# Whole-layer fp32 block kernel (macaron FFN, dilated attention plus RG-LRU mixer, per-layer-embedding gate) with hi/lo float32r matmuls and a planned weight stream

A Trainium2 kernel in Tile, reviewed for correctness before it was run.

## The reference

~~~python
import jax, jax.numpy as jnp
from jax import lax
import numpy as np
D_MODEL = 2048
BATCH = 1
SEQ = 256
DEPTH = 1
HEAD_DIM = 128
N_KV_HEADS = 4
DILATED_PATTERNS = ((128, 1), (512, 4), (2048, 16))
N_PATTERNS = len(DILATED_PATTERNS)
N_Q_HEADS = N_KV_HEADS * N_PATTERNS
Q_WIDTH = N_Q_HEADS * HEAD_DIM
KV_WIDTH = N_KV_HEADS * HEAD_DIM
ATTN_OUT_WIDTH = N_KV_HEADS * HEAD_DIM
ROT_DIMS = HEAD_DIM // 4
ROPE_THETA = 500000.0
LRU_WIDTH = D_MODEL - ATTN_OUT_WIDTH
LRU_BLOCK_WIDTH = 128
LRU_BLOCKS = LRU_WIDTH // LRU_BLOCK_WIDTH
CONV_WIDTH = 4
LRU_C = 8.0
IN_PROJ_WIDTH = Q_WIDTH + 2 * KV_WIDTH + 2 * LRU_WIDTH
D_FF = 256 * ((8 * D_MODEL // 3 + 255) // 256)
D_PLE = 256
LN_EPS = 1e-5
DEEPNORM_ALPHA = (2.0 * DEPTH) ** 0.25
DEEPNORM_BETA = (8.0 * DEPTH) ** -0.25
kernel_name = 'hybrid_rglru_dilated_attn_macaron_deepnorm'
def layer_norm(x, g, b):
    xf = x.astype(jnp.float32)
    mu = xf.mean(-1, keepdims=True)
    var = jnp.square(xf - mu).mean(-1, keepdims=True)
    y = (xf - mu) * lax.rsqrt(var + LN_EPS)
    return (y * g.astype(jnp.float32) + b.astype(jnp.float32)).astype(x.dtype)
def swiglu(x, w_gate, w_up, w_down):
    return (jax.nn.silu(x @ w_gate) * (x @ w_up)) @ w_down
def partial_rotary(t, positions):
    half = ROT_DIMS // 2
    inv_freq = jnp.power(jnp.float32(ROPE_THETA), -jnp.arange(half, dtype=jnp.float32) * (2.0 / ROT_DIMS))
    ang = positions.astype(jnp.float32)[:, None, :, None] * inv_freq
    cos = jnp.cos(ang).astype(t.dtype)
    sin = jnp.sin(ang).astype(t.dtype)
    t1 = t[..., :half]
    t2 = t[..., half:ROT_DIMS]
    return jnp.concatenate([t1 * cos - t2 * sin, t2 * cos + t1 * sin, t[..., ROT_DIMS:]], axis=-1)
def dilated_window_attention(q, k, v, window, dilation):
    b, h, s, dh = q.shape
    span = window // dilation
    blk = span
    sub_len = s // dilation
    pad = (-sub_len) % blk
    nb = (sub_len + pad) // blk
    def to_blocks(t):
        t = t.reshape(b, h, sub_len, dilation, dh).swapaxes(2, 3)
        t = jnp.pad(t, ((0, 0), (0, 0), (0, 0), (0, pad), (0, 0)))
        return t.reshape(b, h, dilation, nb, blk, dh)
    def with_prev(t):
        prev = jnp.pad(t, ((0, 0), (0, 0), (0, 0), (1, 0), (0, 0), (0, 0)))[:, :, :, :-1]
        return jnp.concatenate([prev, t], axis=4)
    qb = to_blocks(q)
    kw = with_prev(to_blocks(k))
    vw = with_prev(to_blocks(v))
    scores = jnp.einsum('bhrnqe,bhrnke->bhrnqk', qb, kw,
                        preferred_element_type=jnp.float32) * (dh ** -0.5)
    qi = jnp.arange(blk)[:, None]
    ki = jnp.arange(2 * blk)[None, :]
    dist = qi + blk - ki
    band = (dist >= 0) & (dist <= span)
    not_first = (jnp.arange(nb) > 0)[:, None, None]
    mask = band[None] & (not_first | (ki >= blk)[None])
    scores = jnp.where(mask, scores, -jnp.inf)
    m = scores.max(-1, keepdims=True)
    e = jnp.exp(scores - m)
    den = e.sum(-1, keepdims=True)
    out = jnp.einsum('bhrnqk,bhrnke->bhrnqe', e, vw.astype(jnp.float32)) / den
    lse = (m + jnp.log(den))[..., 0]
    out = out.reshape(b, h, dilation, nb * blk, dh)[:, :, :, :sub_len].swapaxes(2, 3).reshape(b, h, s, dh)
    lse = lse.reshape(b, h, dilation, nb * blk)[..., :sub_len].swapaxes(2, 3).reshape(b, h, s)
    return out, lse
def rg_lru_branch(xb, yb, conv_w, conv_b, w_rgate, b_rgate, w_igate, b_igate, lam):
    b, s, c = xb.shape
    xc = lax.conv_general_dilated(xb, conv_w[:, None, :], window_strides=(1,),
                                  padding=((CONV_WIDTH - 1, 0),),
                                  dimension_numbers=('NWC', 'WIO', 'NWC'),
                                  feature_group_count=c) + conv_b
    xh = xc.reshape(b, s, LRU_BLOCKS, LRU_BLOCK_WIDTH)
    r = jax.nn.sigmoid(jnp.einsum('bsgi,gij->bsgj', xh, w_rgate).reshape(b, s, c) + b_rgate)
    i = jax.nn.sigmoid(jnp.einsum('bsgi,gij->bsgj', xh, w_igate).reshape(b, s, c) + b_igate)
    log_a = -LRU_C * jax.nn.softplus(-lam.astype(jnp.float32)) * r.astype(jnp.float32)
    a = jnp.exp(log_a)
    u = jnp.sqrt(-jnp.expm1(2.0 * log_a)) * (i * xc).astype(jnp.float32)
    def combine(left, right):
        a1, b1 = left
        a2, b2 = right
        return a1 * a2, a2 * b1 + b2
    _, hseq = lax.associative_scan(combine, (a, u), axis=1)
    return hseq.astype(xb.dtype) * jax.nn.gelu(yb)
def hybrid_mixer(h, positions, w_in, conv_w, conv_b, w_rgate, b_rgate, w_igate, b_igate, lam, w_out):
    b, s, _ = h.shape
    proj = h @ w_in
    q, k, v, xb, yb = jnp.split(proj, [Q_WIDTH, Q_WIDTH + KV_WIDTH, Q_WIDTH + 2 * KV_WIDTH,
                                       Q_WIDTH + 2 * KV_WIDTH + LRU_WIDTH], axis=-1)
    q = q.reshape(b, s, N_PATTERNS, N_KV_HEADS, HEAD_DIM).transpose(2, 0, 3, 1, 4)
    k = k.reshape(b, s, N_KV_HEADS, HEAD_DIM).transpose(0, 2, 1, 3)
    v = v.reshape(b, s, N_KV_HEADS, HEAD_DIM).transpose(0, 2, 1, 3)
    q = partial_rotary(q, positions)
    k = partial_rotary(k, positions)
    outs = []
    lses = []
    for g, (window, dilation) in enumerate(DILATED_PATTERNS):
        o, l = dilated_window_attention(q[g], k, v, window, dilation)
        outs.append(o)
        lses.append(l)
    weights = jax.nn.softmax(jnp.stack(lses), axis=0)
    attn = jnp.einsum('gbhs,gbhse->bshe', weights, jnp.stack(outs))
    attn = attn.reshape(b, s, ATTN_OUT_WIDTH).astype(h.dtype)
    rec = rg_lru_branch(xb, yb, conv_w, conv_b, w_rgate, b_rgate, w_igate, b_igate, lam)
    return jnp.concatenate([attn, rec], axis=-1) @ w_out
def setup_inputs(seed: int = 0) -> dict:
    key = jax.random.key(seed)
    ks = jax.random.split(key, 32)
    f32 = jnp.float32
    def nrm(k, shape, scale):
        return jax.random.normal(k, shape, f32) * scale
    x = jax.random.normal(ks[0], (BATCH, SEQ, D_MODEL), f32)
    p = jax.random.normal(ks[1], (DEPTH, BATCH, SEQ, D_PLE), f32)
    offset = jax.random.randint(ks[2], (BATCH, 1), 0, 1024, dtype=jnp.int32)
    positions = (jnp.arange(SEQ, dtype=jnp.int32)[None, :] + offset).astype(jnp.int32)
    a_pow = jax.random.uniform(ks[3], (DEPTH, LRU_WIDTH), f32, minval=0.9, maxval=0.999)
    a_base = a_pow ** (1.0 / LRU_C)
    lru_lambda = jnp.log(a_base) - jnp.log1p(-a_base)
    return {
        'x': x,
        'p': p,
        'positions': positions,
        'ffn1_w_gate': nrm(ks[4], (DEPTH, D_MODEL, D_FF), D_MODEL ** -0.5),
        'ffn1_w_up': nrm(ks[5], (DEPTH, D_MODEL, D_FF), D_MODEL ** -0.5),
        'ffn1_w_down': nrm(ks[6], (DEPTH, D_FF, D_MODEL), D_FF ** -0.5 * DEEPNORM_BETA),
        'ln1_g': 1.0 + nrm(ks[7], (DEPTH, D_MODEL), 0.02),
        'ln1_b': nrm(ks[8], (DEPTH, D_MODEL), 0.02),
        'w_in': nrm(ks[9], (DEPTH, D_MODEL, IN_PROJ_WIDTH), D_MODEL ** -0.5),
        'conv_w': nrm(ks[10], (DEPTH, CONV_WIDTH, LRU_WIDTH), CONV_WIDTH ** -0.5),
        'conv_b': nrm(ks[11], (DEPTH, LRU_WIDTH), 0.02),
        'w_rgate': nrm(ks[12], (DEPTH, LRU_BLOCKS, LRU_BLOCK_WIDTH, LRU_BLOCK_WIDTH), LRU_BLOCK_WIDTH ** -0.5),
        'b_rgate': nrm(ks[13], (DEPTH, LRU_WIDTH), 0.02),
        'w_igate': nrm(ks[14], (DEPTH, LRU_BLOCKS, LRU_BLOCK_WIDTH, LRU_BLOCK_WIDTH), LRU_BLOCK_WIDTH ** -0.5),
        'b_igate': nrm(ks[15], (DEPTH, LRU_WIDTH), 0.02),
        'lru_lambda': lru_lambda,
        'w_out': nrm(ks[16], (DEPTH, D_MODEL, D_MODEL), D_MODEL ** -0.5 * DEEPNORM_BETA),
        'ln2_g': 1.0 + nrm(ks[17], (DEPTH, D_MODEL), 0.02),
        'ln2_b': nrm(ks[18], (DEPTH, D_MODEL), 0.02),
        'ffn2_w_gate': nrm(ks[19], (DEPTH, D_MODEL, D_FF), D_MODEL ** -0.5),
        'ffn2_w_up': nrm(ks[20], (DEPTH, D_MODEL, D_FF), D_MODEL ** -0.5),
        'ffn2_w_down': nrm(ks[21], (DEPTH, D_FF, D_MODEL), D_FF ** -0.5 * DEEPNORM_BETA),
        'ln3_g': 1.0 + nrm(ks[22], (DEPTH, D_MODEL), 0.02),
        'ln3_b': nrm(ks[23], (DEPTH, D_MODEL), 0.02),
        'w_ple_proj': nrm(ks[24], (DEPTH, D_PLE, D_MODEL), D_PLE ** -0.5),
        'w_ple_gate': nrm(ks[25], (DEPTH, D_MODEL, D_MODEL), D_MODEL ** -0.5),
    }
def reference(x, p, positions, ffn1_w_gate, ffn1_w_up, ffn1_w_down, ln1_g, ln1_b,
              w_in, conv_w, conv_b, w_rgate, b_rgate, w_igate, b_igate, lru_lambda, w_out,
              ln2_g, ln2_b, ffn2_w_gate, ffn2_w_up, ffn2_w_down, ln3_g, ln3_b,
              w_ple_proj, w_ple_gate):
    for i in range(DEPTH):
        x = layer_norm(DEEPNORM_ALPHA * x + 0.5 * swiglu(x, ffn1_w_gate[i], ffn1_w_up[i], ffn1_w_down[i]),
                       ln1_g[i], ln1_b[i])
        mix = hybrid_mixer(x, positions, w_in[i], conv_w[i], conv_b[i], w_rgate[i], b_rgate[i],
                           w_igate[i], b_igate[i], lru_lambda[i], w_out[i])
        x = layer_norm(DEEPNORM_ALPHA * x + mix, ln2_g[i], ln2_b[i])
        x = layer_norm(DEEPNORM_ALPHA * x + 0.5 * swiglu(x, ffn2_w_gate[i], ffn2_w_up[i], ffn2_w_down[i]),
                       ln3_g[i], ln3_b[i])
        x = x + jax.nn.sigmoid(x @ w_ple_gate[i]) * (p[i] @ w_ple_proj[i])
    return x
_drawn_inputs = setup_inputs
def setup_inputs(seed=0):
    import zlib
    import numpy as np
    out = dict(_drawn_inputs(seed))
    spreads = {}
    factors = {'ln1_g': 3.066,
     'conv_b': 2.98,
     'b_rgate': 30.862,
     'b_igate': 22.402,
     'ln2_g': 3.108,
     'ln2_b': 3.124,
     'ln3_g': 8.976,
     'ln3_b': 9.143,
     'ln1_b': 2.693}
    for name, (base, spread) in spreads.items():
        noise = np.random.default_rng([zlib.crc32(name.encode()), seed]).standard_normal(out[name].shape)
        drawn = base * np.exp(spread * noise) if base else spread * noise
        out[name] = __import__('jax').numpy.asarray(drawn.astype(out[name].dtype))
    for name, factor in factors.items():
        out[name] = (out[name] * factor).astype(out[name].dtype)
    return out
~~~

## The kernel

A first version; none has passed the check yet.

The kernel runs the entire transformer block on one core with every large weight matrix streamed once, in the order fixed by `make_plan`. Each weight tile of the planned stream and each activation it multiplies is split into a float32r high part and a low remainder, so that two or three fast matmuls stand in for one fp32 product. Loads and splits run a few entries ahead under `AHEAD` and `SLOTS`. Attention, LRU, gating and layer-norm residual work are Python generators stepped by `tick` between the dense matmuls, and `group_b` accumulates token-major projections in column halves.

~~~python
import concourse.bass as bass
import concourse.tile as tile
from concourse import mybir
from concourse.masks import make_identity
F32 = mybir.dt.float32
F32R = mybir.dt.float32r
I32 = mybir.dt.int32
AF = mybir.ActivationFunctionType
ALU = mybir.AluOpType
AX = mybir.AxisListType
P = 128
D = 2048
S = 256
KB = D // P
FF = 5632
NCH = FF // 512
QW, KVW, LRU = 1536, 512, 1536
C_X = QW + 2 * KVW
C_Y = C_X + LRU
HOOKS = (4, 5, 6, 7)
D_PLE = 256
HD = 128
ALPHA = 2.0 ** 0.25
EPS = 1e-5
SCALE = HD ** -0.5
GELU_C = 2.0 * 0.7978845608028654
NEG = -1e30
TWO_PI_PARTS = (6.25, 0.03125, 1.9350051879882812e-3, 3.0199159819567529e-7)
MAGIC = 12582912.0
AHEAD = 6
SLOTS = 7
LINE = 16
PI_IN = 3.1415925
class Block:
    def __init__(self, tc, ins, out):
        self.tc, self.nc, self.i, self.out = tc, tc.nc, ins, out
        self.n = 0
    def tile(self, pool, shape, dt, tag):
        self.n += 1
        return pool.tile(shape, dt, tag=tag, name=f"{tag}_{self.n}")
    def wide(self, shape=(P, 4, 256), dt=F32):
        return self.tile(self.work, list(shape), dt, "w4")
    def wide_r(self, shape=(P, 4, 256)):
        return self.tile(self.work, list(shape), F32R, "w4")
    def narrow(self):
        return self.tile(self.work1, [P, 256], F32, "w1")
    def bank(self):
        return self.tile(self.psum, [P, 512], F32, "mm")
    def split(self, hi, lo, src, pool=False):
        self.nc.scalar.copy(hi, src)
        (self.nc.gpsimd if pool else self.nc.vector).tensor_tensor(lo, src, hi.bitcast(F32), op=ALU.subtract)
    def load(self, q):
        e = self.plan[q]
        if e.get("load"):
            e["load"]()
        e["raw"] = self.tile(self.wraw, [P, 2, 512], F32, "raw")
        for k in e["parts"]:
            self.nc.sync.dma_start(e["raw"][:, k, :], e["src"][:, k, :])
    def shifted(self, pool, tag, lines):
        t = self.tile(pool, [P, 1024 + 7 * LINE], F32R, tag)
        return t[:, lines * LINE:lines * LINE + 1024].rearrange("p (k c) -> p k c", k=2)
    def prepare_hi(self, q):
        while self.loaded < min(len(self.plan), q + 4):
            self.load(self.loaded)
            self.loaded += 1
        e = self.plan[q]
        if e.get("split"):
            e["split"]()
        if e["work"]:
            e["hi"], e["lo"] = self.wide_r((P, 2, 512)), self.wide_r((P, 2, 512))
        else:
            e["hi"] = self.shifted(self.whi, "hi", e["shift"][0])
            e["lo"] = self.shifted(self.wlo, "lo", e["shift"][1])
            self.live += 1
        for k in e["parts"]:
            self.nc.scalar.copy(e["hi"][:, k, :], e["raw"][:, k, :])
    def prepare_lo(self, q):
        e = self.plan[q]
        eng = self.nc.gpsimd if e["pool"] else self.nc.vector
        for k in e["parts"]:
            eng.tensor_tensor(e["lo"][:, k, :], e["raw"][:, k, :], e["hi"][:, k, :].bitcast(F32), op=ALU.subtract)
    def advance(self, need=0):
        end = min(self.limit, self.taken + AHEAD)
        while self.ready < end and (self.plan[self.ready]["work"] or self.live < SLOTS):
            self.prepare_hi(self.ready)
            self.ready += 1
            self.advance_lo(self.ready - 1 if self.taken else self.ready)
        self.advance_lo(min(need, self.ready))
    def advance_lo(self, end):
        while self.ready_lo < end:
            self.prepare_lo(self.ready_lo)
            self.ready_lo += 1
    def take(self):
        self.advance(self.taken + 1)
        e = self.plan[self.taken]
        self.taken += 1
        self.advance()
        return e
    def done(self, e):
        if not e["work"]:
            self.live -= 1
        self.advance()
    def step(self, queue):
        if queue:
            try:
                next(queue[0])
            except StopIteration:
                queue.pop(0)
    def tick_lru(self):
        self.step(self.lru_q)
    def tick(self):
        self.ticks += 1
        if self.ticks % 2:
            self.tick_lru()
        for queue in (self.att_q, self.gate_q, self.res_q):
            self.step(queue)
    def finish(self, queue):
        while queue:
            for _ in queue[0]:
                pass
            queue.pop(0)
    def make_plan(self):
        i = self.i
        plan = self.plan = []
        def add(w, r0, c0, n=1, **kw):
            for j in range(n):
                plan.append({"src": self.rows2(w, r0 + 256 * j, c0), "work": False, "pool": False,
                             "parts": [slice(0, 2)], "shift": (0, 0), **kw})
        def ffn(name, shifts):
            g, u, d = (i[f"{name}_w_{v}"] for v in ("gate", "up", "down"))
            for c in range(NCH):
                sg, su = shifts[c]
                add(g, 0, c * 512, 8, shift=sg)
                add(u, 0, c * 512, 8, shift=su)
                if c:
                    down(d, (c - 1) * 512, shift=((c - 1) % 8,) * 2)
            q = len(plan)
            down(d, (NCH - 1) * 512)
            for e in plan[q:q + 2]:
                e["work"] = True
        def down(w, r0, **kw):
            for n in range(4):
                add(w, r0, n * 512, 2, **kw)
        w, wo = i["w_in"], i["w_out"]
        both = [((c, c), (c, c)) for c in range(8)]
        ffn("ffn1", both + [((0, 4), (0, 4)), ((4, 0), (4, 0)), ((2, 6), (2, 6))])
        for j in range(8):
            plan[j]["load"] = lambda j=j: self.load_x(j)
            plan[j]["split"] = lambda j=j: self.split_x(j)
            plan[16 + j]["load"] = lambda j=j: self.load_acc(j)
        plan[0]["parts"] = [slice(0, 1), slice(1, 2)]
        v0 = len(plan)
        add(w, 0, QW + KVW, 8)
        for g in range(3):
            add(w, 0, C_X + g * 512, 8)
        for h in range(4):
            add(w, 0, h * 512, 8, shift=(h + 1,) * 2)
        for g in range(3):
            add(w, 0, C_Y + g * 512, 8)
            down(wo, g * 512)
        q = len(plan)
        down(wo, 3 * 512)
        for e in plan[q:q + 2]:
            e["work"] = True
        f0 = len(plan)
        ffn("ffn2", [((0, c), (c, 0)) for c in range(8)] + [((4, 2), (2, 4)), ((4, 6), (6, 4)), ((6, 2), (1, 5))])
        p0 = len(plan)
        for n in range(4):
            add(i["w_ple_proj"], 0, n * 512)
        q = len(plan)
        for n in range(4):
            add(i["w_ple_gate"], 0, n * 512, 8, shift=(n + 4 if n else 0,) * 2)
        for q in (v0, f0, p0):
            for e in plan[q:q + 3]:
                e["work"] = e["pool"] = True
        for e in plan[q + 6:q + 8] + plan[-2:]:
            e["work"] = True
        plan[p0]["load"], plan[p0]["split"] = self.load_p, self.split_p
        self.xraw = {}
        self.limit = len(plan)
        self.loaded = self.ready = self.ready_lo = self.taken = self.live = 0
        self.ticks = 0
        self.lru_q, self.att_q, self.gate_q, self.res_q = [], [], [], []
    def rows2(self, w, r0, c0):
        return w[r0:r0 + 256, c0:c0 + 512].rearrange("(k p) c -> p k c", p=P)
    def mm(self, out, lhsT, rhs, start, stop):
        self.nc.tensor.matmul(out, lhsT=lhsT, rhs=rhs, start=start, stop=stop, skip_group_check=True)
    def mm_stationary_w(self, bank, b, hi, lo, k, kb, tok, start, stop):
        bv = bank.rearrange("p (s t) -> p s t", s=2)
        c = slice(b * P, (b + 1) * P)
        self.mm(bv[:, :, tok], hi[:, k, c], self.xT[:, kb, :, tok], start, False)
        self.mm(bv[:, 0, tok], lo[:, k, c], self.xT[:, kb, 0, tok], False, stop)
    def mm_moving_w(self, bank, act, hi, lo, start, stop):
        ah, al = act
        self.mm(bank, ah, hi, start, False)
        self.mm(bank, ah, lo, False, False)
        self.mm(bank, al, hi, False, stop)
    def x_act(self, kb, t):
        ts = slice(t * P, (t + 1) * P)
        return self.xT[:, kb, 0, ts], self.xT[:, kb, 1, ts]
    def tokens_a(self, e, j, banks, tok, first, on_block=None):
        for b in range(4):
            for k in range(2):
                kb = 2 * j + k
                self.mm_stationary_w(banks[b], b, e["hi"], e["lo"], k, kb, tok, kb == 0 and first, kb == KB - 1)
            if on_block and j == 7:
                on_block(b, banks[b])
    def tokens_b(self, e, j, bank, t, cols=slice(0, 512)):
        for k in range(2):
            kb = 2 * j + k
            self.mm_moving_w(bank[:, cols], self.x_act(kb, t), e["hi"][:, k, cols], e["lo"][:, k, cols], kb == 0, kb == KB - 1)
    def group_a(self, on_block, boundary=False):
        banks = [self.bank() for _ in range(4)]
        if not boundary:
            for j in range(8):
                e = self.take()
                self.tokens_a(e, j, banks, slice(0, 256), True, on_block)
                self.done(e)
                self.tick()
            return
        es = []
        self.limit = self.taken + 8
        for j in range(8):
            es.append(self.take())
            self.tokens_a(es[j], j, banks, slice(0, P), True)
            if j == 1:
                self.advance_lo(self.ready)
            if j in HOOKS:
                self.ln_transpose(1, HOOKS.index(j))
        self.limit = len(self.plan)
        self.res_q.append(self.ln_residual())
        for j in range(8):
            self.tokens_a(es[j], j, banks, slice(P, 256), False, on_block)
            self.done(es[j])
            self.tick()
    def group_b(self, on_bank, boundary=False):
        if not boundary:
            banks = [self.bank() for _ in range(2)]
            for j in range(8):
                e = self.take()
                for t in range(2):
                    for c in (slice(0, 256), slice(256, 512)):
                        self.tokens_b(e, j, banks[t], t, c)
                self.done(e)
                self.tick()
            for t in range(2):
                on_bank(t, banks[t])
            return
        es = []
        bank = self.bank()
        self.limit = self.taken + 8
        for j in range(8):
            es.append(self.take())
            self.tokens_b(es[j], j, bank, 0)
            if j == 1:
                self.advance_lo(self.ready)
            if j in HOOKS:
                self.ln_transpose(1, HOOKS.index(j))
        self.limit = len(self.plan)
        self.res_q.append(self.ln_residual())
        bank1 = self.bank()
        for j in range(8):
            self.tokens_b(es[j], j, bank1, 1)
            self.done(es[j])
            self.tick()
        on_bank(0, bank)
        on_bank(1, bank1)
    def group_b_last(self, on_part):
        es = []
        bank = self.bank()
        for j in range(8):
            es.append(self.take())
            self.tokens_b(es[j], j, bank, 0)
        on_part(0, bank, slice(0, 512))
        for h in range(2):
            cols = slice(h * 256, h * 256 + 256)
            bank = self.bank()
            for j in range(8):
                self.tokens_b(es[j], j, bank, 1, cols)
            on_part(1, bank, cols)
    def evac_a(self, bank, dst):
        c = self.narrow()
        self.nc.scalar.copy(c, bank[:, 256:])
        self.nc.vector.tensor_tensor(dst, bank[:, :256], c, op=ALU.add)
    def into_acc(self, bank, t, n, first):
        a = self.acc[:, t, n * 512:(n + 1) * 512]
        if first:
            self.nc.vector.scalar_tensor_tensor(a, a, ALPHA, bank, op0=ALU.mult, op1=ALU.add)
        else:
            self.nc.vector.tensor_tensor(a, a, bank, op=ALU.add)
    def down_mm(self, acts, es, t, n, first, mid=None):
        ah, al = acts
        ts = slice(t * P, (t + 1) * P)
        bank = self.bank()
        for k in range(4):
            if k == 2 and mid:
                mid()
            e = es[k // 2]
            self.mm_moving_w(bank, (ah[:, k, ts], al[:, k, ts]), e["hi"][:, k % 2, :], e["lo"][:, k % 2, :], k == 0, k == 3)
        self.into_acc(bank, t, n, first)
    def down(self, acts, first):
        for n in range(4):
            es = [self.take(), self.take()]
            for t in range(2):
                self.down_mm(acts, es, t, n, first)
                self.tick()
            for e in es:
                self.done(e)
    def down_last(self, acts):
        es, st = [], [self.tile(self.small, [P, 4, 6], F32, "bst") for _ in range(2)]
        for n in range(4):
            es.append([self.take(), self.take()])
            self.down_mm(acts, es[n], 0, n, False)
            self.ln_stats(st[0], 0, n)
        self.ln_norm(st[0], 0)
        for n in range(4):
            self.down_mm(acts, es[n], 1, n, False, mid=(lambda: self.ln_transpose(0, 0)) if n == 1 else None)
            self.ln_stats(st[1], 1, n)
            if n < 3:
                for e in es[n]:
                    self.done(e)
            if n > 0:
                self.ln_transpose(0, n)
        self.ln_norm(st[1], 1)
        for e in es[3]:
            self.done(e)
    def ln_stats(self, st, t, n):
        self.nc.vector.bn_stats(st[:, n, :], self.acc[:, t, n * 512:(n + 1) * 512])
    def ln_norm(self, st, t):
        nc = self.nc
        mv = self.tile(self.small, [P, 2], F32, "mv")
        nc.vector.bn_aggr(mv, st)
        ve = self.tile(self.small, [P, 1], F32, "ve")
        nc.vector.tensor_scalar(ve, mv[:, 1:2], EPS, None, op0=ALU.add)
        rs = self.tile(self.small, [P, 1], F32, "rs")
        nc.gpsimd.tensor_tensor(rs, ve, self.mhalf, op=ALU.pow)
        for n in range(4):
            a = self.acc[:, t, n * 512:(n + 1) * 512]
            nc.vector.tensor_scalar(a, a, mv[:, 0:1], rs, op0=ALU.subtract, op1=ALU.mult)
    def ln_transpose(self, t, n):
        nc = self.nc
        ts = slice(t * P, (t + 1) * P)
        p0 = 96 + 32 * self.which
        bank = self.bank()
        z = self.tile(self.qk, [P, 4, P], F32, "qk")
        for q in range(4):
            kb = 4 * n + q
            nc.tensor.transpose(bank[:, q * P:(q + 1) * P], self.acc[:, t, kb * P:(kb + 1) * P], self.ident)
        for q in range(4):
            kb = 4 * n + q
            nc.scalar.activation(z[:, q, :], bank[:, q * P:(q + 1) * P], AF.Identity,
                                 bias=self.par[:, p0 + 16 + kb:p0 + 17 + kb], scale=self.par[:, p0 + kb:p0 + kb + 1])
        self.split(self.xT[:, 4 * n:4 * n + 4, 0, ts], self.xT[:, 4 * n:4 * n + 4, 1, ts], z)
    def ln_residual(self):
        nc, i = self.nc, self.i
        self.which += 1
        names = [f"ln{self.which}_{v}" for v in "gb"]
        for n in range(4):
            gb = self.wide((P, 2, 512))
            for q, v in enumerate(names):
                nc.sync.dma_start(gb[:, q, :], i[v][n * 512:(n + 1) * 512].partition_broadcast(P))
            for t in range(2):
                a = self.acc[:, t, n * 512:(n + 1) * 512]
                nc.gpsimd.tensor_tensor(a, a, gb[:, 0, :], op=ALU.mult)
                nc.gpsimd.tensor_tensor(a, a, gb[:, 1, :], op=ALU.add)
                yield
    def swiglu(self, boundary):
        nc = self.nc
        pend = None
        for c in range(NCH):
            gate = []
            def on_gate(b, bank):
                g = self.narrow()
                self.evac_a(bank, g)
                s = self.narrow()
                nc.scalar.activation(s, g, AF.Sigmoid)
                nc.vector.tensor_tensor(g, g, s, op=ALU.mult)
                gate.append(g)
            self.group_a(on_gate, boundary and c == 0)
            if c == 1 and not boundary:
                self.res_q.append(self.tables())
            ah, al = self.wide_r(), self.wide_r()
            def on_up(b, bank):
                u = self.narrow()
                self.evac_a(bank, u)
                nc.vector.scalar_tensor_tensor(u, gate[b], 0.5, u, op0=ALU.mult, op1=ALU.mult)
                self.split(ah[:, b, :], al[:, b, :], u)
            self.group_a(on_up)
            if pend is not None:
                self.down(pend, c == 1)
            pend = (ah, al)
        self.down_last(pend)
    def setup(self):
        nc, i = self.nc, self.i
        c = self.const
        self.ident = c.tile([P, P], F32, name="ident")
        make_identity(nc, self.ident)
        self.mhalf = c.tile([P, 1], F32, name="mhalf")
        nc.gpsimd.memset(self.mhalf, -0.5)
        self.par = c.tile([P, 192], F32, name="par")
        self.trig = c.tile([P, 2, 2, 16], F32, name="trig")
        self.dec = c.tile([P, 2, 12], F32, name="dec")
    def tables(self):
        nc, i = self.nc, self.i
        nc.sync.dma_start(self.par, i["par"])
        self.mask = self.const.tile([P, 3, 256], F32, name="mask")
        nc.sync.dma_start(self.mask, i["mask"])
        yield
        self.decay_table()
        yield
        self.rope_table()
    def rope_table(self):
        nc, i = self.nc, self.i
        tmp = self.narrow()
        pi = self.tile(self.small, [P, 2], I32, "posi")
        nc.gpsimd.dma_start(pi, i["pos"])
        pf = tmp[:, 96:98]
        nc.vector.tensor_copy(pf, pi)
        inv = tmp[:, 112:128]
        nc.gpsimd.dma_start(inv, i["inv"].partition_broadcast(P))
        ang, k, r = (tmp[:, 32 * q:32 * q + 32].rearrange("p (t f) -> p t f", t=2) for q in range(3))
        for q in range(2):
            nc.vector.tensor_scalar(ang[:, q, :], inv, pf[:, q:q + 1], None, op0=ALU.mult)
        nc.vector.tensor_scalar(k, ang, 0.15915494309189535, MAGIC, op0=ALU.mult, op1=ALU.add)
        nc.vector.tensor_scalar(k, k, MAGIC, None, op0=ALU.subtract)
        for n, part in enumerate(TWO_PI_PARTS):
            nc.vector.scalar_tensor_tensor(r, k, -part, r if n else ang, op0=ALU.mult, op1=ALU.add)
        nc.vector.tensor_scalar(r, r, PI_IN, -PI_IN, op0=ALU.min, op1=ALU.max)
        nc.scalar.activation(self.trig[:, 1], r, AF.Sin)
        nc.vector.tensor_scalar(k, r, -1.0, None, op0=ALU.mult)
        nc.vector.tensor_tensor(k, k, r, op=ALU.max)
        nc.vector.tensor_scalar(k, k, -1.0, 1.5707963267948966, op0=ALU.mult, op1=ALU.add)
        nc.scalar.activation(self.trig[:, 0], k, AF.Sin)
    def decay_table(self):
        nc = self.nc
        tmp = self.narrow()
        lam = self.par[:, 84:96]
        nl, z, s, s2, h = (tmp[:, 12 * q:12 * q + 12] for q in range(5))
        nc.vector.tensor_scalar(nl, lam, -1.0, None, op0=ALU.mult)
        nc.vector.tensor_tensor(z, nl, lam, op=ALU.max)
        nc.scalar.activation(z, z, AF.Exp, scale=-1.0)
        nc.vector.tensor_scalar(s, z, 2.0, None, op0=ALU.add)
        nc.vector.reciprocal(s, s)
        nc.vector.tensor_tensor(s, s, z, op=ALU.mult)
        nc.vector.tensor_tensor(s2, s, s, op=ALU.mult)
        nc.vector.tensor_scalar(h, s2, 1.0 / 17.0, None, op0=ALU.mult)
        for d in (15.0, 13.0, 11.0, 9.0, 7.0, 5.0, 3.0):
            nc.vector.scalar_tensor_tensor(h, h, 1.0 / d, s2, op0=ALU.add, op1=ALU.mult)
        nc.vector.scalar_tensor_tensor(h, h, 1.0, s, op0=ALU.add, op1=ALU.mult)
        nc.vector.tensor_scalar(nl, nl, 0.0, None, op0=ALU.max)
        nc.vector.scalar_tensor_tensor(h, h, 2.0, nl, op0=ALU.mult, op1=ALU.add)
        nc.vector.tensor_scalar(self.dec[:, 0, :], h, -8.0, None, op0=ALU.mult)
        nc.vector.tensor_scalar(self.dec[:, 1, :], h, -4.0, None, op0=ALU.mult)
    def lru(self, g, xb):
        nc, i = self.nc, self.i
        wg = self.wide((P, 2, 4, P))
        wr, wi = wg[:, 0], wg[:, 1]
        nc.gpsimd.dma_start(wr, i["w_rgate"][4 * g:4 * g + 4].rearrange("g i j -> i g j"))
        nc.gpsimd.dma_start(wi, i["w_igate"][4 * g:4 * g + 4].rearrange("g i j -> i g j"))
        xc = self.wide()
        w = lambda b, j: self.par[:, 4 * (4 * g + b) + j:4 * (4 * g + b) + j + 1]
        for bs in ((0, 1), (2, 3)):
            for b in bs:
                nc.vector.tensor_scalar(xc[:, b, :], xb[:, b, :], w(b, 3), self.par[:, 48 + 4 * g + b:49 + 4 * g + b],
                                        op0=ALU.mult, op1=ALU.add)
            for d in (1, 2, 3):
                for b in bs:
                    o = xc[:, b, d:]
                    nc.vector.scalar_tensor_tensor(o, xb[:, b, :256 - d], w(b, 3 - d), o, op0=ALU.mult, op1=ALU.add)
            yield
        yield
        r, ig = self.wide(), self.wide()
        for b in range(4):
            gb = 4 * g + b
            bank = self.bank()
            self.mm(bank[:, :256], wr[:, b, :], xc[:, b, :], True, True)
            self.mm(bank[:, 256:], wi[:, b, :], xc[:, b, :], True, True)
            nc.scalar.activation(r[:, b, :], bank[:, :256], AF.Sigmoid, bias=self.par[:, 60 + gb:61 + gb])
            nc.scalar.activation(ig[:, b, :], bank[:, 256:], AF.Sigmoid, bias=self.par[:, 72 + gb:73 + gb])
            if b % 2:
                yield
        nc.gpsimd.tensor_tensor(ig, ig, xc, op=ALU.mult)
        th = self.wide()
        for b in range(4):
            gb = 4 * g + b
            nc.scalar.activation(th[:, b, :], r[:, b, :], AF.Tanh, scale=self.dec[:, 1, gb:gb + 1])
        yield
        for b in range(4):
            gb = 4 * g + b
            nc.scalar.activation(r[:, b, :], r[:, b, :], AF.Exp, scale=self.dec[:, 0, gb:gb + 1])
        nc.scalar.activation(th, th, AF.Sqrt, scale=-1.0)
        yield
        nc.vector.scalar_tensor_tensor(th, r, 1.0, th, op0=ALU.add, op1=ALU.mult)
        yield
        nc.gpsimd.tensor_tensor(ig, ig, th, op=ALU.mult)
        yield
        hs = self.wide()
        for b in range(4):
            nc.vector.tensor_tensor_scan(hs[:, b, :], r[:, b, :], ig[:, b, :], 0.0, op0=ALU.mult, op1=ALU.add)
        self.hs.append(hs)
    def lru_gate(self, y, hs, rec):
        nc = self.nc
        ah, al = self.wide_r(), self.wide_r()
        rec.extend((ah, al))
        q = self.wide()
        nc.scalar.activation(q, y, AF.Square)
        nc.gpsimd.tensor_tensor(hs, y, hs, op=ALU.mult)
        yield
        nc.vector.tensor_scalar(q, q, 0.044715, 1.0, op0=ALU.mult, op1=ALU.add)
        nc.vector.tensor_tensor(q, q, y, op=ALU.mult)
        yield
        nc.scalar.activation(q, q, AF.Sigmoid, scale=GELU_C)
        yield
        nc.vector.tensor_tensor(q, hs, q, op=ALU.mult)
        yield
        nc.scalar.copy(ah, q)
        yield
        nc.vector.tensor_tensor(al, q, ah.bitcast(F32), op=ALU.subtract)
    def attention(self, h, qks):
        nc = self.nc
        for t in range(2):
            cs = self.trig[:, 0, t:t + 1, :].to_broadcast([P, 4, 16])
            sn = self.trig[:, 1, t:t + 1, :].to_broadcast([P, 4, 16])
            a = self.narrow().rearrange("p (q g f) -> p q g f", q=4, g=4)
            t1, t2 = qks[t][:, :, 0:16], qks[t][:, :, 16:32]
            nc.vector.tensor_tensor(a[:, 0], t1, cs, op=ALU.mult)
            nc.vector.tensor_tensor(a[:, 1], t2, sn, op=ALU.mult)
            nc.vector.tensor_tensor(a[:, 2], t2, cs, op=ALU.mult)
            nc.vector.tensor_tensor(a[:, 3], t1, sn, op=ALU.mult)
            nc.vector.tensor_tensor(t1, a[:, 0], a[:, 1], op=ALU.subtract)
            nc.vector.tensor_tensor(t2, a[:, 2], a[:, 3], op=ALU.add)
        yield
        qT = self.wide()
        for t in range(2):
            bank = self.bank()
            for g in range(4):
                nc.tensor.transpose(bank[:, g * P:(g + 1) * P], qks[t][:, g, :], self.ident)
            nc.scalar.copy(qT[:, :, t * P:(t + 1) * P], bank.rearrange("p (g t) -> p g t", g=4))
        yield
        prs, ps = [self.wide((P, 3, 256)) for _ in range(2)], [self.narrow() for _ in range(2)]
        for t in range(2):
            nk = (t + 1) * P
            for gs in ([0, 1, 2],) if t == 0 else ([0, 1], [2]):
                bank = self.bank()
                for q, g in enumerate(gs):
                    self.mm(bank[:, q * nk:(q + 1) * nk], qT[:, g, t * P:(t + 1) * P], qT[:, 3, :nk], True, True)
                bv = bank[:, :len(gs) * nk].rearrange("p (q k) -> p q k", k=nk)
                gv = slice(gs[0], gs[-1] + 1)
                nc.vector.tensor_tensor(prs[t][:, gv, :nk], bv, self.mask[:, gv, 256 - nk:], op=ALU.add)
        dens, mxs = ([self.tile(self.small, [P, 1], F32, n) for _ in range(2)] for n in ("den", "mx"))
        for t in range(2):
            nc.vector.tensor_reduce(mxs[t], prs[t][:, :, :(t + 1) * P], AX.XY, ALU.max)
            nc.vector.tensor_scalar(mxs[t], mxs[t], -SCALE, None, op0=ALU.mult)
        yield
        for t in range(2):
            pv = prs[t][:, :, :(t + 1) * P]
            nc.scalar.activation(pv, pv, AF.Exp, bias=mxs[t], scale=SCALE, accum_out=dens[t])
        yield
        for t in range(2):
            nk = (t + 1) * P
            pv, s = prs[t], ps[t][:, :nk]
            nc.vector.reciprocal(dens[t], dens[t])
            nc.vector.tensor_tensor(s, pv[:, 0, :nk], pv[:, 1, :nk], op=ALU.add)
            nc.vector.tensor_tensor(s, s, pv[:, 2, :nk], op=ALU.add)
            nc.vector.tensor_scalar(s, s, dens[t], None, op0=ALU.mult)
        yield
        bank = self.bank()
        nc.tensor.transpose(bank[:, 0:P], ps[0][:, :P], self.ident)
        nc.tensor.transpose(bank[:, P:2 * P], ps[1][:, :P], self.ident)
        nc.tensor.transpose(bank[:, 2 * P:3 * P], ps[1][:, P:], self.ident)
        pT = self.tile(self.qk, [P, 3 * P], F32, "qk")
        nc.scalar.copy(pT, bank[:, :3 * P])
        yield
        ob = self.bank()
        hc = slice(h * P, (h + 1) * P)
        self.mm(ob[:, :P], self.v[:, 0, hc], pT[:, :P], True, True)
        self.mm(ob[:, P:2 * P], self.v[:, 0, hc], pT[:, P:2 * P], True, False)
        self.mm(ob[:, P:2 * P], self.v[:, 1, hc], pT[:, 2 * P:], False, True)
        nc.scalar.copy(self.att[0][:, h, :], ob[:, :256])
        yield
        nc.vector.tensor_tensor(self.att[1][:, h, :], ob[:, :256], self.att[0][:, h, :].bitcast(F32), op=ALU.subtract)
    def channels(self):
        got = []
        def on_block(b, bank):
            if b == 0:
                got.append(self.wide())
            self.evac_a(bank, got[0][:, b, :])
        self.group_a(on_block)
        return got[0]
    def mixer(self):
        nc = self.nc
        self.v = self.wide((P, 2, 512))
        self.group_b(lambda t, bank: nc.scalar.copy(self.v[:, t, :], bank), boundary=True)
        self.hs = []
        for g in range(3):
            xb = self.channels()
            self.lru_q.append(self.lru(g, xb))
        for h in range(4):
            qks = []
            def on_bank(t, bank):
                qk = self.tile(self.qk, [P, 4, P], F32, "qk")
                nc.scalar.copy(qk, bank.rearrange("p (g c) -> p g c", g=4))
                qks.append(qk)
            self.group_b(on_bank)
            if h == 0:
                self.att = (self.wide_r(), self.wide_r())
            self.att_q.append(self.attention(h, qks))
        act = self.att
        for g in range(3):
            y = self.channels()
            self.finish(self.att_q)
            rec = []
            while len(self.hs) <= g:
                self.tick_lru()
            self.gate_q.append(self.lru_gate(y, self.hs[g], rec))
            self.down(act, g == 0)
            self.finish(self.gate_q)
            act = rec
        self.down_last(act)
    def ple_proj(self):
        nc, i = self.nc, self.i
        for n in range(4):
            e = self.take()
            o = self.wide((P, 2, 512))
            for t in range(2):
                ts = slice(t * P, (t + 1) * P)
                bank = self.bank()
                for k in range(2):
                    self.mm_moving_w(bank, (self.pT[:, k, ts], self.pT[:, 2 + k, ts]), e["hi"][:, k, :], e["lo"][:, k, :], k == 0, k == 1)
                nc.scalar.copy(o[:, t, :], bank)
            self.done(e)
            self.pp.append(o)
    def ple_out(self, n, store, t, bank, cols=slice(0, 512)):
        nc = self.nc
        w = cols.stop - cols.start
        c = slice(n * 512 + cols.start, n * 512 + cols.stop)
        s = self.tile(self.qk, [P, 512], F32, "qk")[:, :w]
        nc.scalar.activation(s, bank[:, cols], AF.Sigmoid)
        nc.vector.tensor_tensor(s, s, self.pp[n][:, t, cols], op=ALU.mult)
        nc.vector.tensor_tensor(s, s, self.acc[:, t, c], op=ALU.add)
        store.dma_start(self.out[t * P:(t + 1) * P, c], s)
    def ple_gate(self):
        for n in range(3):
            self.group_b(lambda t, bank: self.ple_out(n, self.nc.gpsimd, t, bank), boundary=n == 0)
        self.group_b_last(lambda t, bank, cols: self.ple_out(3, self.nc.sync, t, bank, cols))
    def load_x(self, j):
        if j % 2 == 0:
            self.xraw[j // 2] = self.wide()
        raw = self.xraw[j // 2][:, 2 * (j % 2):2 * (j % 2) + 2, :]
        self.nc.sync.dma_start(raw, self.i["xT"][j * 256:(j + 1) * 256].rearrange("(k p) t -> p k t", p=P))
    def split_x(self, j):
        raw = self.xraw[j // 2][:, 2 * (j % 2):2 * (j % 2) + 2, :]
        self.split(self.xT[:, 2 * j:2 * j + 2, 0, :], self.xT[:, 2 * j:2 * j + 2, 1, :], raw)
    def load_p(self):
        self.praw = self.narrow(), self.narrow()
        for k in range(2):
            self.nc.sync.dma_start(self.praw[k], self.i["pT"][k * P:(k + 1) * P, :])
    def split_p(self):
        self.pT, self.pp = self.wide_r(), []
        for k in range(2):
            self.split(self.pT[:, k, :], self.pT[:, 2 + k, :], self.praw[k])
    def load_acc(self, j):
        t, h = j % 2, j // 2
        cols = slice(h * 512, (h + 1) * 512)
        self.nc.sync.dma_start(self.acc[:, t, cols], self.i["x"][t * P:(t + 1) * P, cols])
    def build(self):
        tc = self.tc
        with (
            tc.tile_pool(name="wraw", bufs=5) as self.wraw,
            tc.tile_pool(name="whi", bufs=SLOTS) as self.whi,
            tc.tile_pool(name="wlo", bufs=SLOTS) as self.wlo,
            tc.tile_pool(name="work", bufs=12) as self.work,
            tc.tile_pool(name="const", bufs=1) as self.const,
            tc.tile_pool(name="small", bufs=2) as self.small,
            tc.tile_pool(name="work1", bufs=6) as self.work1,
            tc.tile_pool(name="qkp", bufs=3) as self.qk,
            tc.tile_pool(name="psum", bufs=8, space=bass.MemoryType.PSUM) as self.psum,
            tc.manual_schedule(),
        ):
            self.xT = self.const.tile([P, KB, 2, S], F32R, name="xT")
            self.acc = self.const.tile([P, 2, D], F32, name="acc")
            self.make_plan()
            self.setup()
            self.which = 0
            self.swiglu(False)
            self.mixer()
            self.swiglu(True)
            self.ple_proj()
            self.ple_gate()
_NAMES = ["ffn1_w_gate", "ffn1_w_up", "ffn1_w_down", "ln1_g", "ln1_b", "w_in", "w_rgate", "w_igate", "w_out",
          "ln2_g", "ln2_b", "ffn2_w_gate", "ffn2_w_up", "ffn2_w_down", "ln3_g", "ln3_b", "w_ple_proj", "w_ple_gate"]
def kernel(**inputs):
    import numpy as np
    import concourse.bacc as bacc
    from concourse.bass_utils import run_bass_kernel_spmd
    a = {n: np.ascontiguousarray(np.asarray(inputs[n])[0]) for n in _NAMES}
    x = np.asarray(inputs["x"])[0]
    a["x"] = np.ascontiguousarray(x)
    a["xT"] = np.ascontiguousarray(x.T)
    a["pT"] = np.ascontiguousarray(np.asarray(inputs["p"])[0, 0].T)
    a["pos"] = np.ascontiguousarray(np.asarray(inputs["positions"]).reshape(2, P).T)
    def col(v):
        return np.asarray(v)[0].reshape(12, P).T
    cw = np.asarray(inputs["conv_w"])[0].reshape(4, 12, P).transpose(2, 1, 0).reshape(P, 48)
    a["par"] = np.ascontiguousarray(np.concatenate(
        [cw] + [col(inputs[n]) for n in ("conv_b", "b_rgate", "b_igate", "lru_lambda")]
        + [np.asarray(inputs[f"ln{q}_{v}"])[0].reshape(KB, P).T for q in (1, 2, 3) for v in "gb"], axis=1))
    w = a["w_in"]
    qk = w[:, :2048].reshape(D, 4, 4, HD).swapaxes(1, 2).reshape(D, 2048)
    a["w_in"] = np.ascontiguousarray(np.concatenate([qk, w[:, 2048:]], axis=1))
    a["inv"] = (500000.0 ** (-np.arange(16) * (2.0 / 32))).astype(np.float32)
    dist = np.arange(P)[:, None] + P - np.arange(256)[None, :]
    keep = np.stack([(dist >= 0) & (dist % d == 0) & (dist <= w) for w, d in ((128, 1), (512, 4), (2048, 16))], axis=1)
    a["mask"] = np.where(keep, 0.0, NEG).astype(np.float32)
    nc = bacc.Bacc("TRN2", target_bir_lowering=False, num_devices=1)
    arrays, aps = {}, {}
    for n, v in a.items():
        arrays[f"in_{n}_dram"] = v
        aps[n] = nc.dram_tensor(f"in_{n}_dram", v.shape, mybir.dt.from_np(v.dtype), kind="ExternalInput").ap()
    out = nc.dram_tensor("out_0_dram", (S, D), F32, kind="ExternalOutput").ap()
    with tile.TileContext(nc) as tc:
        Block(tc, aps, out).build()
    r = run_bass_kernel_spmd(nc, [arrays], core_ids=[0])
    return np.asarray(r.results[0]["out_0_dram"]).reshape(1, S, D)
~~~

## The check

The check is the build for the chip, then a run in the instruction-level simulator with its race detector on. The run must end, and the outputs must be finite and agree with the reference within bounds. The ways it can end:

A. it passes
B. a data race: two accesses to the same memory (SBUF, PSUM or DRAM) that nothing orders
C. a semaphore race: a wait that different increments can meet, or an increment or clear that is not ordered with a wait and can change what the wait sees
D. deadlock or hang: instructions wait on each other for ever, whether the build finds the cycle, the simulator stops, or the run times out
E. NaN or inf turns up in an output or on the way
F. wrong values: finite, but they differ from the reference by more than the check allows
G. a read of memory that was never written or still holds another tile's data, or an access out of bounds
H. the build refuses the kernel: no space, an operand or instruction that the hardware rules do not allow, or a check of the builder such as low-precision accumulation
I. the chip stops the program with an error

## The review, before the run

**Least trusted: accumulation flags in `group_b`, ordinary path.** One bank per token half is filled by `for c in (slice(0, 256), slice(256, 512)): self.tokens_b(e, j, banks[t], t, c)`. `tokens_b` passes `kb == 0` as `start` for each half. The Trainium skill's PSUM page says a starting matmul clears the written bits of the whole 2 KiB bank on its quadrants, whatever columns it writes. A later non-starting matmul overwrites where the bit is clear.

- j = 0, columns 0:256: kb 0 starts, then kb 1 adds.
- j = 0, columns 256:512: kb 0 starts again in the same bank, so the bits of columns 0:256 are cleared while that sum is open.
- j = 1, columns 0:256: kb 2 arrives with `start=False`, finds clear bits and overwrites. The products of kb 0 and 1 are lost, 256 of 2048 inputs.
- Columns 256:512 come out right.

The path serves all four heads, whose columns 0:256 hold the queries of patterns 0 and 1, and `ple_gate` for n = 1 and 2. Losing an eighth of the contraction is about a 35% error in those values. They feed a softmax and the final sigmoid, so the result is finite but wrong. `skip_group_check=True` silences any complaint about the second open group.

An element-wise `start` would not rescue the kernel. In the boundary `group_a`, the second token half uses `first=False` and never starts. It relies on the first half's start having cleared the whole bank. The two places need opposite rules.

**Other PSUM use, safe.** LRU gates, transposes and scores put several starts in one bank, but each is a single closed matmul. In `ob`, the two-matmul group starts after the other has closed. `group_b_last` takes a fresh bank per half. The boundary `group_b` and `down_mm` use all 512 columns at once. Bank pressure peaks at about 6 of 8.

**Slots, counted in code order.**
- `raw`: four loads ahead plus one entry awaiting its low part gives 5 of 5.
- `hi`/`lo`: the `live` counter keeps 7. Held groups of eight have 2 or 3 `work` entries, so every `take` finds its entry prepared.
- `w1`: four gates, `c` and `u` give 6 of 6.
- `qk`: at most 3 of 3.
- `w4`: the mixer peaks at 11. `down_last` before `v` and before FFN2 needs 2 + 4 + 6 = 12 of 12. Before the PLE projection, `pT` makes 13.
- The thirteenth is the low part of the third projection entry, on GpSimd. It waits for the first two down entries. Their last readers are PE matmuls that need nothing from GpSimd, so this looks like a stall. It becomes a deadlock if those matmuls do wait, directly or not, for that GpSimd write or for GpSimd work behind it.

**Space.** About 200,000 bytes per partition, under the usable 208 KiB.

**Layouts, safe.** `par` columns match 48/60/72/84/96. The query/key column permutation matches the `g` index. Mask distances match both blocks. `wo` row groups follow `att`, `rec0`, `rec1`, `rec2`. The rebound `q` in `make_plan` marks gate entries 2 and 3 as `work`, which still leaves six ordinary ones.

**Ordering, safe.** `ln_residual` gets eight ticks before `acc` is next used. The hooks transpose token half 1 before its matmuls and before the in-place scale. Tile derives the semaphores, so races are unlikely.

**Numerics, safe.** Merging three patterns under one maximum equals the lse-weighted sum. The tanh form gives sqrt(1 − a²), with a non-negative Sqrt argument. Sin arguments are clamped. Masked scores of −1e30 go to zero. `prs[0]` is read only where it was written.

Chances: A 5%, B 1%, C 1%, D 9%, E 2%, F 77%, G 2%, H 3%, I 0%.

Forecast: F.

## The result

The version gave wrong values.

~~~text
output 0 (1, 256, 2048): relative error 1.524e-01 (under 2e-2 is asked for); farthest at (0, 94, 192): 2.336570978164673 for 11.731444358825684
~~~

## The repair

A later version passed the same check. Against the failing version:

~~~diff
--- before.py
+++ after.py
@@ -27,8 +27,8 @@
 NEG = -1e30
 TWO_PI_PARTS = (6.25, 0.03125, 1.9350051879882812e-3, 3.0199159819567529e-7)
 MAGIC = 12582912.0
-AHEAD = 6
-SLOTS = 7
+AHEAD = 7
+SLOTS = 9
 LINE = 16
 PI_IN = 3.1415925
 class Block:
@@ -56,9 +56,6 @@
         e["raw"] = self.tile(self.wraw, [P, 2, 512], F32, "raw")
         for k in e["parts"]:
             self.nc.sync.dma_start(e["raw"][:, k, :], e["src"][:, k, :])
-    def shifted(self, pool, tag, lines):
-        t = self.tile(pool, [P, 1024 + 7 * LINE], F32R, tag)
-        return t[:, lines * LINE:lines * LINE + 1024].rearrange("p (k c) -> p k c", k=2)
     def prepare_hi(self, q):
         while self.loaded < min(len(self.plan), q + 4):
             self.load(self.loaded)
@@ -69,8 +66,9 @@
         if e["work"]:
             e["hi"], e["lo"] = self.wide_r((P, 2, 512)), self.wide_r((P, 2, 512))
         else:
-            e["hi"] = self.shifted(self.whi, "hi", e["shift"][0])
-            e["lo"] = self.shifted(self.wlo, "lo", e["shift"][1])
+            o = LINE if e["stationary"] else 0
+            e["hi"] = self.tile(self.whi, [P, 1024 + 4 * LINE], F32R, "hi")[:, o:o + 1024].rearrange("p (k c) -> p k c", k=2)
+            e["lo"] = self.tile(self.wlo, [P, 2, 512], F32R, "lo")
             self.live += 1
         for k in e["parts"]:
             self.nc.scalar.copy(e["hi"][:, k, :], e["raw"][:, k, :])
@@ -125,25 +123,20 @@
         def add(w, r0, c0, n=1, **kw):
             for j in range(n):
                 plan.append({"src": self.rows2(w, r0 + 256 * j, c0), "work": False, "pool": False,
-                             "parts": [slice(0, 2)], "shift": (0, 0), **kw})
-        def ffn(name, shifts):
+                             "parts": [slice(0, 2)], "stationary": False, **kw})
+        def ffn(name):
             g, u, d = (i[f"{name}_w_{v}"] for v in ("gate", "up", "down"))
             for c in range(NCH):
-                sg, su = shifts[c]
-                add(g, 0, c * 512, 8, shift=sg)
-                add(u, 0, c * 512, 8, shift=su)
+                add(g, 0, c * 512, 8, stationary=True)
+                add(u, 0, c * 512, 8, stationary=True)
                 if c:
-                    down(d, (c - 1) * 512, shift=((c - 1) % 8,) * 2)
-            q = len(plan)
+                    down(d, (c - 1) * 512)
             down(d, (NCH - 1) * 512)
-            for e in plan[q:q + 2]:
-                e["work"] = True
-        def down(w, r0, **kw):
+        def down(w, r0):
             for n in range(4):
-                add(w, r0, n * 512, 2, **kw)
+                add(w, r0, n * 512, 2)
         w, wo = i["w_in"], i["w_out"]
-        both = [((c, c), (c, c)) for c in range(8)]
-        ffn("ffn1", both + [((0, 4), (0, 4)), ((4, 0), (4, 0)), ((2, 6), (2, 6))])
+        ffn("ffn1")
         for j in range(8):
             plan[j]["load"] = lambda j=j: self.load_x(j)
             plan[j]["split"] = lambda j=j: self.split_x(j)
@@ -152,29 +145,23 @@
         v0 = len(plan)
         add(w, 0, QW + KVW, 8)
         for g in range(3):
-            add(w, 0, C_X + g * 512, 8)
+            add(w, 0, C_X + g * 512, 8, stationary=True)
         for h in range(4):
-            add(w, 0, h * 512, 8, shift=(h + 1,) * 2)
+            add(w, 0, h * 512, 8)
         for g in range(3):
-            add(w, 0, C_Y + g * 512, 8)
+            add(w, 0, C_Y + g * 512, 8, stationary=True)
             down(wo, g * 512)
-        q = len(plan)
         down(wo, 3 * 512)
-        for e in plan[q:q + 2]:
-            e["work"] = True
         f0 = len(plan)
-        ffn("ffn2", [((0, c), (c, 0)) for c in range(8)] + [((4, 2), (2, 4)), ((4, 6), (6, 4)), ((6, 2), (1, 5))])
+        ffn("ffn2")
         p0 = len(plan)
         for n in range(4):
             add(i["w_ple_proj"], 0, n * 512)
-        q = len(plan)
         for n in range(4):
-            add(i["w_ple_gate"], 0, n * 512, 8, shift=(n + 4 if n else 0,) * 2)
+            add(i["w_ple_gate"], 0, n * 512, 8)
         for q in (v0, f0, p0):
             for e in plan[q:q + 3]:
                 e["work"] = e["pool"] = True
-        for e in plan[q + 6:q + 8] + plan[-2:]:
-            e["work"] = True
         plan[p0]["load"], plan[p0]["split"] = self.load_p, self.split_p
         self.xraw = {}
         self.limit = len(plan)
@@ -239,8 +226,7 @@
             for j in range(8):
                 e = self.take()
                 for t in range(2):
-                    for c in (slice(0, 256), slice(256, 512)):
-                        self.tokens_b(e, j, banks[t], t, c)
+                    self.tokens_b(e, j, banks[t], t)
                 self.done(e)
                 self.tick()
             for t in range(2):
~~~

## Which parts matter

Each of these was run through the same check:

- only the part of the repair at lines 30 to 31 (from `AHEAD = 6`) of the failing version: was refused by the build ("ValueError: Not enough space for pool "qkp" with 6 kb per partition, max_allocated=0 in MemoryType.SB. There was 0.78125 kb per partition left /   Pool allocated at kernel.py:676 /   line 722, in kernel: Block(tc, aps, out).build()")
- only the part of the repair at lines 170 to 172 (from `q = len(plan)`) of the failing version: gave wrong values, as before
- the repair without its part at lines 59 to 61 (from `def shifted(self, pool, tag, lines):`) of the failing version: passed the check
- the repair without its part at lines 170 to 172 (from `q = len(plan)`) of the failing version: passed the check
- the repair without its part at lines 176 to 243 (from `for e in plan[q + 6:q + 8] + plan[-2:]:`) of the failing version: gave wrong values, as before

## Why

**The fault.** The ordinary path of `group_b` opens two accumulation groups in one PSUM bank. For each entry it runs `for c in (slice(0, 256), slice(256, 512)): self.tokens_b(e, j, banks[t], t, c)`. `tokens_b` passes `kb == 0` as `start`, so each column half issues its own starting matmul. The Trainium skill's PSUM page says that a starting matmul clears the written bits of the whole 2 KiB bank on the quadrants it writes. A later non-starting matmul overwrites wherever the bit is clear.

For one bank the events are:

1. j = 0, columns 0:256: kb 0 starts, then kb 1 adds.
2. j = 0, columns 256:512: kb 0 starts in the same bank. The bits of columns 0:256 are now clear, while their data stays.
3. j = 1, columns 0:256: the first matmul of kb 2 has `start=False`, finds clear bits and overwrites. The sum over kb 0 and 1 is lost. Later matmuls add normally.

Columns 0:256 therefore hold 14 of 16 blocks, 1792 of 2048 inputs. Columns 256:512 are complete. `skip_group_check=True` is passed on every matmul, and nothing was raised.

**From there to the message.** The path serves the four mixer heads and `ple_gate` for n = 1 and 2. After the host's permutation, columns 0:256 of a head are the queries of patterns 0 and 1. The reported worst element, `(0, 94, 192)`, lies in output columns 0 to 511. Those belong to `ple_gate` n = 0, which takes the boundary path and starts each bank once. Its error must therefore have come from upstream, through the queries, the attention softmax and the layers after it. A missing eighth of the contraction is about 35% of a typical projected value (the square root of 1/8). The exact 1.524e-01 cannot be derived by hand.

**The repair.** The deciding change replaces the two-half loop by `self.tokens_b(e, j, banks[t], t)`. Each bank then gets one start at kb 0, over all 512 columns. This cures the fault, because no second start falls inside an open group.

The runs point to this place. The repair without its part at lines 176 to 243 gave wrong values as before. That part bundles the `group_b` change with the removal of `for e in plan[q + 6:q + 8] + plan[-2:]:`. The latter only sets `work`, which selects the pool for an entry's `hi` and `lo` tiles and leaves the arithmetic alone. No run separates the two.

**The rest of the repair.**
- `AHEAD = 7` and `SLOTS = 9` alone were refused for space: two more slots each in `whi` and `wlo` leave no room for `qkp`.
- The part at lines 170 to 172 alone left the values wrong, and the repair without it passed. The `q` it drops is rebound by `for q in (v0, f0, p0)` before use.
- The repair without its removal of `shifted` passed.
- The new `stationary` offset, the narrower `lo` tiles and the dropped `work` marks on down projections change placement and prefetch depth only. This rests on reading the code; they were not run alone.

The smallest repair the evidence supports is the `group_b` line alone in the failing version; not run.

## On a chip

Yes. The skill's PSUM page reports, as measured on trn2, that a second starting matmul in the same bank and quadrant makes the first group's next matmul overwrite its partial sum, with no error raised. A chip would therefore lose the same two blocks in columns 0:256 silently.

## The review in hindsight

The review named the cause and the right letter. The deciding step was to write out the order of starts over j and c for one bank, and to see that the second `kb == 0` falls between kb 1 and kb 2 of the first half. Its cross-check was also sound: the boundary `group_a` passes `first=False` for the second token half and depends on a start that clears the whole bank, so an element-wise start would break that place instead.

The one suspicion left open was slot thirteen of `w4` before the PLE projection. The run reached its outputs, so it was no deadlock in this version. The space estimate of about 200,000 bytes agrees with the build message for the larger `SLOTS`: adding back four tiles of 4544 bytes to the 0.78125 kb left, and taking off the 6 kb of `qkp`, leaves about 12.5 kb free of 208.

The review named both users of the path but did not trace which output columns each one reaches. Worked through, the boundary exception at `n == 0` would have shown that the queries also corrupt output columns whose gate is computed correctly.

## What to carry to other kernels

When a matmul over one PSUM bank is cut into column pieces inside the contraction loop, list the starts per bank rather than per piece. A second start on the same bank and quadrants before the first piece has stopped makes that piece's next matmul overwrite its partial sum, and the chip raises no error. Check whether each bank gets one start over all its columns, whether the pieces sit in separate banks, or whether one piece finishes before the next starts. A flag such as `skip_group_check=True` is a reason to make this list for every call site.
